# A change to a kernel

A Trainium2 kernel in raw Bass. Each change is traced through the code before it is run; then its result is given, and at the end why.

## The inputs

From the reference program:

~~~python
D_MODEL = 1024
BATCH = 1
SEQ = 1024
DEPTH = 1
SB_HEADS = 8
SB_HEAD_DIM = 64
SB_WIDTH = SB_HEADS * SB_HEAD_DIM
Q_BLOCK = 128
SGU_GROUPS = 8
SGU_GROUP_DIM = 64
SGU_WIDTH = SGU_GROUPS * SGU_GROUP_DIM
CHUNK = 128
IN_SPLITS = (SB_WIDTH, SB_WIDTH, SB_WIDTH, SGU_WIDTH, SGU_WIDTH, D_MODEL, D_MODEL)
IN_WIDTH = sum(IN_SPLITS)
N_GROUPS = 4
EXPERTS_PER_GROUP = 8
N_EXPERTS = N_GROUPS * EXPERTS_PER_GROUP
TOP_K = 2
EXPERT_FF = 512
MOE_BLOCK = 128
PLE_DIM = 256
EPS = 1e-6
kernel_name = "hybrid_stickbreak_sgu_hmoe_trunk"
_drawn_inputs = setup_inputs
def setup_inputs(seed: int = 0) -> dict:
    key = jax.random.key(seed)
    ks = jax.random.split(key, 24)
    f32 = jnp.float32
    nrm = lambda k, shape, scale: jax.random.normal(k, shape, f32) * scale
    gain = lambda k, shape: 1.0 + 0.01 * jax.random.normal(k, shape, f32)
    L, D = DEPTH, D_MODEL
    return {
        "x": nrm(ks[0], (BATCH, SEQ, D), 1.0),
        "p": nrm(ks[1], (DEPTH, BATCH, SEQ, PLE_DIM), 1.0),
        "norm_mix": gain(ks[2], (L, D)),
        "w_in": nrm(ks[3], (L, D, IN_WIDTH), D ** -0.5),
        "q_norm": gain(ks[4], (L, SB_HEAD_DIM)),
        "k_norm": gain(ks[5], (L, SB_HEAD_DIM)),
        "sgu_norm": gain(ks[6], (L, SGU_WIDTH)),
        "w_spatial": nrm(ks[7], (L, SGU_GROUPS, CHUNK, CHUNK), CHUNK ** -0.5),
        "b_spatial": gain(ks[8], (L, SGU_GROUPS, CHUNK)),
        "w_up_a": nrm(ks[9], (L, SB_WIDTH, D), SB_WIDTH ** -0.5),
        "w_up_b": nrm(ks[10], (L, SGU_WIDTH, D), SGU_WIDTH ** -0.5),
        "w_out": nrm(ks[11], (L, D, D), D ** -0.5),
        "norm_ffn": gain(ks[12], (L, D)),
        "w_group_router": nrm(ks[13], (L, D, N_GROUPS), D ** -0.5),
        "b_group_router": nrm(ks[14], (L, N_GROUPS), 0.01),
        "w_expert_router": nrm(ks[15], (L, D, N_EXPERTS), D ** -0.5),
        "b_expert_router": nrm(ks[16], (L, N_EXPERTS), 0.01),
        "w_expert_in": nrm(ks[17], (L, N_EXPERTS, D, 2 * EXPERT_FF), D ** -0.5),
        "w_expert_out": nrm(ks[18], (L, N_EXPERTS, EXPERT_FF, D), EXPERT_FF ** -0.5),
        "norm_ple": gain(ks[19], (L, D)),
        "w_ple_gate": nrm(ks[20], (L, D, D), D ** -0.5),
        "w_ple_proj": nrm(ks[21], (L, PLE_DIM, D), PLE_DIM ** -0.5),
    }
def setup_inputs(seed=0):
    import zlib
    import numpy as np
    out = dict(_drawn_inputs(seed))
    spreads = {}
    factors = {'norm_mix': 3.616,
     'q_norm': 95.167,
     'k_norm': 31.635,
     'sgu_norm': 33.829,
     'b_spatial': 20.025,
     'norm_ffn': 9.516,
     'b_group_router': 26.126,
     'b_expert_router': 19.694,
     'norm_ple': 200.0,
     'p': 6.103,
     'w_ple_gate': 8.0,
     'w_ple_proj': 6.106}
    for name, (base, spread) in spreads.items():
        noise = np.random.default_rng([zlib.crc32(name.encode()), seed]).standard_normal(out[name].shape)
        drawn = base * np.exp(spread * noise) if base else spread * noise
        out[name] = __import__('jax').numpy.asarray(drawn.astype(out[name].dtype))
    for name, factor in factors.items():
        out[name] = (out[name] * factor).astype(out[name].dtype)
    return out
~~~

## The kernel

This version passes the check below. Parts that the changes do not touch are left out, as marked.

~~~python
import math
from contextlib import ExitStack
import concourse.bass as bass
from concourse import mybir
F32 = mybir.dt.float32
F32R = mybir.dt.float32r
I32 = mybir.dt.int32
BF16 = mybir.dt.bfloat16
ALU = mybir.AluOpType
ACT = mybir.ActivationFunctionType
AX = mybir.AxisListType
P = 128
D = 1024
T = 1024
KT = D // P
TT = T // P
HALF = 512
HEADS, HD = 8, 64
PAIRS = HEADS // 2
SBW = HEADS * HD
GROUPS, GD = 8, 64
NG, EPG = 4, 8
NE = NG * EPG
FF = 512
PLE = 256
EPS = 1e-6
PARTS = ((0, 0), (0, 1), (1, 0))
# ... lines 28 to 30 left out
UP_STEPS = [(0, 0), (1, 0), (0, 1), (1, 1)] + [(p, h) for p in range(2, KT) for h in range(2)]
# ... lines 32 to 40 left out
def constants(nc, pool, c, c_set, made):
    ident, ones, below, eps, headones, hide = (c[name] for name in ("ident", "ones", "below", "eps", "headones", "hide"))
# ... lines 43 to 65 left out
def front(nc, c, io, dr, keep, ctx, block):
    sem = lambda name: ctx.enter_context(nc.semaphore("a_" + name))
    taken = [0]
    def sb(name, shape):
        words = -(-shape[-1] // 8) * 8
        taken[0] += words
        return keep["small"]("a_" + name, taken[0] - words, shape)
# ... lines 73 to 77 left out
    at = lambda name, kb, shape, dt=F32: keep["at"]("a_" + name, STREAM_KB + kb, shape, dt)
    hT = [at("hT0", 0, [P, KT, T], F32R), at("hT1", 32, [P, KT, T], F32R)]
# ... lines 80 to 127 left out
    def parts(g):
# ... lines 129 to 151 left out
    N = len(units)
# ... lines 153 to 155 left out
    LEAD, TURN = 1, 3
# ... lines 157 to 176 left out
    def _(sp):
# ... lines 178 to 234 left out
    def _(pool):
# ... lines 236 to 247 left out
    def _(act):
# ... lines 249 to 355 left out
        for s in range(N + LEAD + TURN + 1):
# ... lines 357 to 363 left out
            pair = s - (N + LEAD)
# ... lines 365 to 370 left out
    def _(dve):
        link = Chain(dve, dve_step)
# ... lines 373 to 437 left out
        def norm_qk(m):
            i, kind, half = m // 4, m // 2 % 2, m % 2
# ... lines 440 to 475 left out
        for s in range(N + LEAD + TURN + 1):
# ... lines 477 to 484 left out
            pair = s - (N + LEAD)
# ... lines 486 to 490 left out
    def _(pe):
        def turn(src, h, to):
            for j in range(4):
                ins = nc.tensor.transpose(to[:, j * P:(j + 1) * P], src[:, (4 * h + j) * P:(4 * h + j + 1) * P], c["ident"])
# ... lines 495 to 501 left out
        def product(to, operands, first=True, last=True):
# ... lines 503 to 537 left out
        def piece(n, to, kts, first=True, last=True):
            g, half = 8 + (n - U0) // 2, n % 2
# ... lines 540 to 546 left out
        def mix(m):
            i, half = divmod(m, 2)
# ... lines 549 to 581 left out
        def scores(n, step):
# ... lines 583 to 590 left out
            for h in range(2):
                rows = slice(h * HD, (h + 1) * HD)
# ... lines 593 to 603 left out
                    ins = nc.tensor.transpose(bank[4 + G % 3][:, (j % 4) * P:(j % 4 + 1) * P], beta[m % 3][h][:, j * P:(j + 1) * P], c["ident"])
# ... lines 605 to 640 left out
                values(m)
    sems = {"ssq_done": ssq_done, "srt_done": srt_done, "hn_done": hn_done, "hn_turned": hn_turned, "hn_hi": hT_hi, "hn_lo": hT_lo,
            "gain_in": gain_in, "x_in": x_in, "o_done": o_done}
    return {"sems": sems, "early_o": early_o, "ready": {"piece": (proj, NP), "scores": (squashed, 2 * csum[N]), "values": (pv_done, N), "gates": (gate_staged, N),
# ... lines 645 to 662 stand in the diff
EARLY = 5
HIGHS = 16
EMBED = 1 + ALONE
PK = PLE // P
NW = KT + PK
def unit_of(G):
    return max(u for u in range(NU) if GRAN0[u] <= G)
def rank_of(u, side):
    kind, i = UNITS[u]
    if kind == "plain":
        return None
    if kind == "one":
        if i == 0:
            return None
# ... lines 677 to 683 stand in the diff
def load_granule(sp, io, keep, G, experts=None):
# ... lines 685 to 691 stand in the diff
        i = G - NGRAN
        source = (io["w_ple_proj"][0] if i == 0 else io["w_ple_gate"][0, 2 * (i - 1) * P:2 * i * P, :]).rearrange("(p k) n -> p k n", p=P)
    sp.dma_start(keep["ring"][G % RING][:, :, :], source).then_inc(keep["ring_in"][G % RING], 16)
def ring_landed(eng, keep, G):
    eng.wait_ge(keep["ring_in"][G % RING], 16 * (G // RING + 1))
def high_slot(h, j):
    return (WKT * (h + 1) + j) % HIGHS
def unit_of_one(h):
    return UNITS.index(("one", h)) if h < EMBED else NU
def high_part(act, keep, h, j):
    G = GRAN0[unit_of_one(h)] + j // 2
    ring_landed(act, keep, G)
    old = WKT * h + j - HIGHS
    if old >= 0:
        act.wait_ge(keep["freed"], GRAN0[unit_of_one(old // WKT)] + old % WKT // 2 + 1)
    keep["nc"].scalar.copy(keep["hi"][:, high_slot(h, j), :], keep["ring"][G % RING][:, j % 2, :]).then_inc(keep["w_hi"], 1)
def low_part(eng, ns, keep, h, j, made):
    G = GRAN0[unit_of_one(h)] + j // 2
    eng.wait_ge(keep["w_hi"], WKT * h + j + 1)
    ns.tensor_tensor(keep["lo"][G % RING][:, j % 2, :], keep["ring"][G % RING][:, j % 2, :],
                     keep["hi"][:, high_slot(h, j), :].bitcast(F32), ALU.subtract).then_inc(made, 1)
def gather_rows(keep, dr):
    keep["nc"].gpsimd.indirect_dma_start(out=keep["xg"][:, :], out_offset=None, in_=dr["h2"],
                                         in_offset=bass.IndirectOffsetOnAxis(ap=keep["idx_x"][:, 0:1], axis=0),
                                         bounds_check=T - 1, oob_is_err=False).then_inc(keep["xg_in"], 16)
def load_up(sp, io, keep, f, slot, landed):
    for i, w in enumerate((io["w_up_a"], io["w_up_b"])):
        sp.dma_start(keep["stream"][:, 4 + slot, i * HALF:(i + 1) * HALF].rearrange("p (k n) -> p k n", k=4),
                     w[0, :, f * P:(f + 1) * P].rearrange("(k p) n -> p k n", p=P)).then_inc(landed, 16)
def load_gates(sp, dr, keep, n):
    p, half = UP_STEPS[n]
# ... lines 723 to 725 left out
def merge_and_route(nc, c, io, dr, keep, behind, ctx, block):
    sb = lambda name, shape, dt=F32: ctx.enter_context(nc.sbuf_tensor("m_" + name, shape, dt))
    at = lambda name, kb, shape, dt=F32: keep["at"]("m_" + name, kb, shape, dt)
    sem = lambda name: ctx.enter_context(nc.semaphore("m_" + name))
# ... lines 730 to 758 left out
    gain_in, x_in, ssq_done, srt_done = (behind["sems"][name] for name in ("gain_in", "x_in", "ssq_done", "srt_done"))
# ... lines 760 to 765 left out
    hi, lo = keep["o_hi"], keep["o_lo"]
    OPARTS = 2 * 2 * PAIRS + EARLY_O
    up = sem("up"); dve_step = sem("dve_step"); gated = sem("gated"); m_sum = sem("m_sum"); m_hi = sem("m_hi"); m_done = sem("m_done")
    out = sem("out"); x1_done = sem("x1_done"); h2_done = sem("h2_done")
# ... lines 770 to 776 stand in the diff
    first_row = sb("first_row", [P, 1], I32)
    word = sb("word", [P, 2 * TT], I32); piece_i = sb("piece_i", [P, 2, 2 * TT], I32); piece = sb("piece", [P, 2, 2 * TT])
    gmax = sb("gmax", [P, TT, 1]); g_oh = sb("g_oh", [P, NG]); best = sb("best", [P, 1])
    sel = small("sel", GE); esel = sb("esel", [P, 2, EPG]); pick = sb("pick", [P, 2, EPG])
    emax = [sb(f"emax{i}", [P, TT]) for i in range(2)]
    hot = small("hot", [P, 2, NE]); both = small("both", [P, 2, NE]); acc = small("acc", [P, 2, NE])
    key = small("key", [P, 1, NE]); keyed = small("keyed", [P, 2, NE]); code = sb("code", [P, 2]); code_i = sb("code_i", [P, 2], I32)
    part_i = sb("part_i", [P, 4], I32); part = sb("part", [P, 4])
    e_back = sb("e_back", [P, NE]); rank_key = sb("rank_key", [P, NE]); top = sb("top", [P, NE]); top_i = sb("top_i", [P, NE], I32)
    low5 = sb("low5", [P, NE], I32); sorted_en = sb("sorted_en", [P, 2, NE]); alone_en = sb("alone_en", [P, 2, ROUNDS - 1, 2])
    sorted_e, sorted_n = sorted_en[:, 0, :], sorted_en[:, 1, :]
# ... lines 788 to 794 left out
    r_const = sem("r_const"); cols_set = sem("cols_set"); both_done = sem("both_done"); ranked = sem("ranked"); placed = sem("placed"); tabled = sem("tabled")
# ... lines 796 to 824 left out
    def place(dve, link, t):
        dve.wait_ge(ranked, t + 1)
        link(nc.vector.tensor_tensor(key[:, 0, :], psR[:, 0:NE], e_first[:, 0, :], ALU.add))
        link(nc.vector.tensor_tensor(keyed[:, :, :], hot[:, :, :], key[:, :, :].to_broadcast([P, 2, NE]), ALU.mult))
        link(nc.vector.tensor_reduce(code[:, :], keyed[:, :, :], AX.X, ALU.add))
        link(nc.vector.tensor_copy(code_i[:, :], code[:, :]))
        link(nc.vector.tensor_scalar(part_i[:, 0:2], code_i[:, :], 6, None, ALU.arith_shift_right))
        link(nc.vector.tensor_scalar(part_i[:, 2:4], code_i[:, :], TILE - 1, None, ALU.bitwise_and))
        link(nc.vector.tensor_copy(part[:, :], part_i[:, :]))
        if t >= 1:
            dve.wait_ge(tabled, t)
        for i in range(2):
            nc.vector.tensor_scalar(col_of[:, i, :], cols[:, :], part[:, i:i + 1], None, ALU.is_equal)
        for i in range(2):
            for n in range(2):
                ins = nc.vector.tensor_scalar(place_of[:, 2 * i + n, :], places[:, :], part[:, 2 + i:3 + i],
                                              piece[:, n, 2 * t + i:2 * t + i + 1], ALU.is_equal, ALU.mult)
        ins.then_inc(placed, 1)
# ... lines 843 to 845 left out
    def sort_experts(dve, link):
# ... lines 847 to 856 left out
        link(nc.vector.tensor_scalar(low5[:, :], top_i[:, :], NE - 1, None, ALU.bitwise_and))
        link(nc.vector.tensor_scalar(top_i[:, :], top_i[:, :], 5, None, ALU.arith_shift_right))
        link(nc.vector.tensor_scalar(sorted_e, low5[:, :], -1.0, float(NE - 1), ALU.mult, ALU.add))
        nc.vector.tensor_copy(keep["order"][:, :], sorted_e).then_inc(keep["order_kept"], 1)
        link(nc.vector.tensor_copy(sorted_n, top_i[:, :]))
        few = ALONE // 4
        link(nc.vector.tensor_copy(alone_en[:, :, 0::2, 0], sorted_en[:, :, few:ALONE // 2]))
# ... lines 864 to 873 stand in the diff
        link(nc.vector.memset(cum[:, 0:1], 0.0))
        link(nc.vector.tensor_tensor_scan(cum[:, 1:NU + 1], c["ones"][:, 0:NU], most[:, :], 0.0, ALU.mult, ALU.add))
        nc.vector.tensor_copy(keep["cum"][:, :], cum[:, :]).then_inc(keep["plan_kept"], 1)
        nc.vector.tensor_scalar(keep["last"][:, 0:NU], cum[:, 1:NU + 1], -1.0, None, ALU.add).then_inc(keep["plan_kept"], 1)
        nc.vector.tensor_scalar(keep["last"][:, NU:], cum[:, NU:], -2.0, None, ALU.add).then_inc(keep["plan_kept"], 1)
    def columns_of_blocks(dve, link):
# ... lines 880 to 888 stand in the diff
        link(nc.vector.tensor_tensor(offset[:, 0, :], offset[:, 0, :], strides[:, :], ALU.mult))
        link(nc.vector.tensor_tensor(col0[:, :, :], col0[:, :, :], offset[:, :, :].to_broadcast([P, 2, NU]), ALU.add))
        link(nc.vector.tensor_tensor(col0[:, :, :], col0[:, :, :], inside[:, :, :].to_broadcast([P, 2, NU]), ALU.mult))
        link(nc.vector.tensor_reduce(bcol[:, :], col0[:, :, :], AX.X, ALU.add))
        for s in range(2):
            nc.vector.tensor_scalar(spread[:, s, :], c["ident"][:, 0:NBLK], bcol[:, s:s + 1], None, ALU.mult).then_inc(cols_spread, 1)
# ... lines 895 to 897 left out
    def keep_tables(dve):
        dve.wait_ge(tabled, TT)
        nc.vector.tensor_copy(tabT[:, :, :], psTab[:, 0:CH * TILE].rearrange("p (c n) -> p c n", c=CH)).then_inc(tab_kept, 1)
# ... lines 901 to 904 left out
    def rows_of_blocks(dve):
        x_rows, y_rows = (keep["rows"][:, i, :] for i in range(2))
        dve.wait_ge(rows_made, 2)
        nc.vector.tensor_scalar(y_rows, psTab[:, TILE:TILE + NBLK], -1.0, float(2 * T), ALU.mult, ALU.add).then_inc(keep["rows_kept"], 1)
# ... lines 909 to 924 left out
        nc.scalar.activation(e_exp[:, :], e_sum[:, :], ACT.Exp).then_inc(d_exp, 1)
    def routing_constants():
        iota = lambda out, pattern, base, mult: nc.gpsimd.iota(out, pattern, base=base, channel_multiplier=mult,
                                                               allow_small_or_imprecise_dtypes=True).then_inc(r_const, 1)
# ... lines 929 to 936 stand in the diff
        iota(word[:, :], [[-2 * P, TT], [-1, 2]], 2 * T, -2)
        iota(blk[:, :], [[0, 1]], 0, 1)
        iota(e_back[:, :], [[-1, NE]], NE - 1, 0)
        steps_of = strides[:, :].rearrange("p (m i) -> p m i", i=3)
        iota(steps_of[:, :, 0:2], [[0, ROUNDS], [0, 2]], 2, 0)
        iota(steps_of[:, :, 2:3], [[0, ROUNDS], [0, 1]], 1, 0)
# ... lines 943 to 956 left out
    def up_ready(eng, p):
        if p < len(EARLY_UPS):
            eng.wait_ge(*behind["up_split"][p])
# ... lines 960 to 976 left out
    def _(sp):
# ... lines 978 to 1034 left out
    def _(pool):
# ... lines 1036 to 1045 left out
    def _(act):
# ... lines 1047 to 1066 left out
        for n in range(2 * KT):
            p, half = UP_STEPS[n]
# ... lines 1069 to 1108 left out
    def _(dve):
        link = Chain(dve, dve_step)
# ... lines 1111 to 1120 left out
        def merge(n, first=(), second=()):
            p, half = UP_STEPS[n]
# ... lines 1123 to 1156 left out
        merge(2 * KT - 1, (0, 1), (3,))
        for g in range(4, 8):
            low_w(g)
        dve.wait_ge(gain_in, GAINS + 16)
# ... lines 1161 to 1167 stand in the diff
            dve.wait_ge(signal, 1)
        link(nc.vector.memset(acc[:, 0, :], 0.0))
        link(nc.vector.tensor_scalar(piece_i[:, 1, :], word[:, :], TILE - 1, None, ALU.bitwise_and))
        link(nc.vector.tensor_tensor(piece_i[:, 0, :], word[:, :], piece_i[:, 1, :], ALU.subtract))
# ... lines 1172 to 1213 left out
    def _(pe):
        for n in range(2 * KT):
            p, half = UP_STEPS[n]
# ... lines 1217 to 1221 left out
            for i in (1, 0):
                if n == 0 and i == 0:
                    pe.wait_ge(*behind["ready"]["gates"])
                steps = [(k, a, b) for k in range(PAIRS) for a, b in PARTS]
# ... lines 1226 to 1255 left out
                    ins = nc.tensor.transpose(psT[h][:, k * P:(k + 1) * P], x1[:, t % 2, (4 * h + k) * P:(4 * h + k + 1) * P], c["ident"])
# ... lines 1257 to 1305 left out
        half = lambda s: slice(s * TILE, (s + 1) * TILE)
        for s in range(2):
            nc.tensor.matmul(psTab[half(s), 0:1], tabT[:, 0, :], c["ident"][:, s:s + 1], start=True, stop=True).then_inc(first_made, 1)
# ... lines 1309 to 1312 left out
    def columns_turned(pe):
        pe.wait_ge(cols_spread, 2)
        nc.tensor.matmul(psR[:, 0:2 * NBLK], c["ones"], spread.rearrange("p s b -> p (s b)"), start=True, stop=True).then_inc(cols_turned, 1)
    def rows_turned(pe):
# ... lines 1317 to 1322 left out
    return {**behind["sems"], "columns_turned": columns_turned, "rows_turned": rows_turned, "gated": gated, "p_hi": hi, "p_lo": lo, "p_turned": turned}
def experts_and_embedding(nc, c, io, dr, keep, sems, ctx, block):
    sb = lambda name, shape, dt=F32: ctx.enter_context(nc.sbuf_tensor("e_" + name, shape, dt))
    at = lambda name, kb, shape, dt=F32: keep["at"]("e_" + name, kb, shape, dt)
    sem = lambda name: ctx.enter_context(nc.semaphore("e_" + name))
    FK = FF // P
    HELD = 6
    EARLY_KT = 6
    AHEAD = 5
    ring, hi, lo = keep["ring"], keep["hi"], keep["lo"]
    idx_x, xg = keep["idx_x"], keep["xg"]
    idx_y = sb("idx_y", [P, 1], I32)
    rows = keep["rows"]
    xT = at("xT", 20, [P, KT, P])
    xS = [at("x0", 20, [P, KT, P], F32R), at("x1", 24, [P, KT, P], F32R)]
    sil = at("sil", 28, [P, FF]); hid = at("hid", 30, [P, FF])
    hT = at("hT", 32, [P, FK, P])
    hS = [at("h0", 32, [P, FK, P], F32R), at("h1", 34, [P, FK, P], F32R)]
    y = at("y", 36, [P, D])
    psX, psY = keep["banks"][6:8], keep["banks"][0:2]
    psG, psU = keep["banks"][2:4]
    psH = [keep["banks"][4 + i][:, 0:2 * P] for i in range(2)]
    held = sem("held")
    freed, w_hi, w_lo = keep["freed"], keep["w_hi"], keep["w_lo"]
    idx_set, xg_in = keep["idx_set"], keep["xg_in"]
    idy_set = sem("idy_set"); y_out = sem("y_out"); y_free = keep["y_free"]
    x_turned = keep["x_turned"]; x_act = sem("x_act"); x_dve = sem("x_dve"); gate_done = sem("gate_done"); up_done = sem("up_done")
    silu = sem("silu"); h_done = sem("h_done"); h_turned = sem("h_turned"); h_act = sem("h_act"); h_dve = sem("h_dve")
    y_done = sem("y_done"); y_act = keep["y_act"]; y_dve = keep["y_dve"]
# ... lines 1352 to 1369 left out
    gain_in, ssq_done, srt_done, hn_done, hn_turned, hn_hi, hn_lo, o_done, gated, p_hi, p_lo, p_turned = (sems[name] for name in (
# ... lines 1371 to 1373 left out
    ROWS = [2 * 16 * TT // 2] * 2 + [0] * (XR - 2)
    x_in = sems["x_in"] + [own(f"x_in{i}") for i in range(2, XR)]
    ys_in = [own(f"ys_in{i}") for i in range(2)]; o_out = [own(f"o_out{i}") for i in range(XR)]
    embedded = own("embedded"); emb_kept = own("emb_kept")
# ... lines 1378 to 1383 stand in the diff
        return eng.value_load(keep["cum"][0:1, u:u + 1], min_val=u, max_val=MAXB)
    def last_block(eng, u):
        return eng.value_load(keep["last"][0:1, u:u + 1], min_val=u, max_val=MAXB - 1)
    def but_last(eng, u, body):
        first, last = first_block(eng, u), last_block(eng, u)
        with eng.If(last > first):
            with eng.Fori(first, last) as g:
                body(g)
        return last
    kind_of = lambda u: UNITS[u][0] if u < NU else None
    def load_when_free(sp, G, es):
# ... lines 1395 to 1401 stand in the diff
        sp.wait_ge(order_kept, 1)
        for u in range(FIXED, NU):
            sides = 1 if kind_of(u) == "one" else 2
            es = [sp.value_load(keep["order"][0:1, r:r + 1], min_val=0, max_val=NE - 1) for r in [rank_of(u, s) for s in range(sides)]]
            for G in range(GRAN0[u], GRAN0[u + 1]):
                load_when_free(sp, G, es)
            if u == FIXED:
                sp.wait_ge(freed, GRAN0[1])
                sp.wait_ge(rows_kept, 2)
                sp.dma_start(pt[:, :, :], io["p"][0, 0].rearrange("(t p) n -> p t n", p=P)).then_inc(pt_in, 16)
        for G in range(NGRAN, NGRAN + NW // 2):
            load_when_free(sp, G, None)
            if G == NGRAN + 1:
                sp.wait_ge(freed, GRAN0[NU - 1] + 2)
                sp.dma_start(gain[:, :], io["norm_ple"].to_broadcast([P, D])).then_inc(gain_in, 16)
        sp.wait_ge(freed, GRAN0[NU - 1] + 6)
# ... lines 1418 to 1441 left out
    def _(pool):
        def gather(g):
            pool.wait_ge(idx_set, g + 1)
            pool.sem_inc(held, 1)
            gather_rows(keep, dr)
        def stored(g):
            pool.wait_ge(y_out, 16 * g)
            pool.sem_inc(y_free, 1)
        def scatter(g):
            pool.wait_ge(idy_set, g + 1)
            pool.wait_ge(y_act, g + 2)
            pool.wait_ge(y_dve, g + 2)
            pool.sem_inc(held, 1)
            nc.gpsimd.indirect_dma_start(out=dr["ys"], out_offset=bass.IndirectOffsetOnAxis(ap=idx_y[:, 0:1], axis=0),
                                         in_=y[:, :], in_offset=None, bounds_check=2 * T - 1, oob_is_err=False).then_inc(y_out, 16)
# ... lines 1457 to 1461 left out
        last = last_block(pool, NU - 1)
# ... lines 1463 to 1467 left out
        for g in (before_last, last):
            stored(g)
            scatter(g)
        pool.wait_ge(y_out, 16 * last + 16)
        pool.sem_inc(all_out, 1)
    @block.scalar
# ... lines 1474 to 1480 stand in the diff
                    nc.scalar.copy(xT[:, 4 * i:4 * i + 4, :], four(psX[i])).then_inc(x_act, 1)
            else:
                for i in range(2):
                    nc.scalar.copy(xS[0][:, 4 * i:4 * i + 4, :], four(psX[i])).then_inc(x_act, 1)
            for work, numbers in between:
                work(numbers)
            act.wait_ge(rows_kept, 2)
            nc.scalar.copy(idx_x[:, :], rows[:, 0, bass.ds(g + 1, 1)]).then_inc(idx_set, 1)
        def highs(u, js):
            if kind_of(u) == "one":
                for j in js:
                    high_part(act, keep, UNITS[u][1], j)
        def high_p(numbers):
            for i in numbers:
                act.wait_ge(p_turned, TURNED + i + 1)
                nc.scalar.copy(pS[0][:, 2 * i:2 * i + 2], psX[i % 2][:, :].rearrange("p (t k n) -> p t k n", t=2, k=PK)).then_inc(p_hi, 1)
# ... lines 1497 to 1499 left out
        def step(g, kind, after, between=()):
            act.wait_ge(gate_done, 2 * g + 2)
            nc.scalar.activation(sil[:, :], psG[:, :], ACT.Silu).then_inc(silu, 1)
            if kind != "one":
                act.wait_ge(h_turned, 2 * g + 1)
                nc.scalar.copy(hT[:, 0:2, :], two(psH[0])).then_inc(h_act, 2)
            else:
                for i in range(2):
                    act.wait_ge(h_turned, 2 * g + i + 1)
                    nc.scalar.copy(hS[0][:, 2 * i:2 * i + 2, :], two(psH[i])).then_inc(h_act, 1)
            if after:
                high_x(g + 1, after)
            for work, numbers in between:
                work(numbers)
            act.wait_ge(y_done, 4 * g + 2)
            act.sem_inc(held, 1)
# ... lines 1516 to 1529 stand in the diff
        def keep_embedding(i):
            t, n = divmod(i, 2)
            act.wait_ge(embedded, i + 1)
            nc.scalar.copy(emb[t][:, n * HALF:(n + 1) * HALF], psE[i % 4][:, :]).then_inc(emb_kept, 1)
        def square(t):
# ... lines 1535 to 1539 left out
            nc.scalar.activation(srt[:, t:t + 1], ssq[:, t:t + 1], ACT.Sqrt, bias=c["eps"], scale=1.0 / D).then_inc(srt_done, 1)
        def high(t):
            for h in range(2):
                act.wait_ge(hn_turned, HALVES + 2 * t + h + 1)
                nc.scalar.copy(hnS[0][t % 2][:, 4 * h:4 * h + 4, :], four(psT[h])).then_inc(hn_hi, 1)
# ... lines 1545 to 1561 left out
                high(t)
            if t + 1 < TT:
                square(t + 1)
            if t >= 1:
                sigmoid(t - 1)
# ... lines 1567 to 1573 stand in the diff
                for i in range(2):
                    dve.wait_ge(x_act, 2 * g + i + 1)
                    dve.sem_inc(x_dve, 1)
            else:
                for i in range(2):
                    dve.wait_ge(x_act, 2 * g + i + 1)
                    nc.vector.tensor_tensor(xS[1][:, 4 * i:4 * i + 4, :], four(psX[i]), xS[0][:, 4 * i:4 * i + 4, :].bitcast(F32),
                                            ALU.subtract).then_inc(x_dve, 1)
        def lows(u, js):
            if kind_of(u) == "one":
                for j in js:
                    low_part(dve, nc.vector, keep, UNITS[u][1], j, w_lo)
# ... lines 1586 to 1593 left out
        def step(g, kind, after, between=()):
            dve.wait_ge(silu, g + 1)
            dve.wait_ge(up_done, 2 * g + 2)
            for i in range(2):
                fcols = slice(i * 2 * P, (i + 1) * 2 * P)
                nc.vector.tensor_tensor(hid[:, fcols], sil[:, fcols], psU[:, fcols], ALU.mult).then_inc(h_done, 1)
            if kind != "one":
                dve.wait_ge(h_turned, 2 * g + 2)
                nc.vector.tensor_copy(hT[:, 2:4, :], two(psH[1])).then_inc(h_dve, 2)
            else:
                for i in range(2):
                    dve.wait_ge(h_act, 2 * g + i + 1)
                    nc.vector.tensor_tensor(hS[1][:, 2 * i:2 * i + 2, :], two(psH[i]), hS[0][:, 2 * i:2 * i + 2, :].bitcast(F32),
                                            ALU.subtract).then_inc(h_dve, 1)
            if after:
                low_x(g + 1, after)
            for work, numbers in between:
                work(numbers)
# ... lines 1612 to 1624 stand in the diff
        link = Chain(dve, dve_step)
        def sum_experts(t):
            dve.wait_ge(ys_in[t % 2], 16 * (t // 2 + 1))
            dve.wait_ge(x_in[t % XR], ROWS[t % XR] + 16 * (t // XR + 1))
            x = xs[:, t % XR]
# ... lines 1630 to 1655 left out
        for t in range(TT + 1):
# ... lines 1657 to 1661 left out
                norm(t + 1)
            if t >= 1:
                finish(t - 1)
            if t + 2 < TT:
# ... lines 1666 to 1676 stand in the diff
            pe.wait_ge(h_done, 2 * g + i + 1)
            for k in range(2 * i, 2 * i + 2):
                ins = nc.tensor.transpose(psH[i][:, k % 2 * P:(k % 2 + 1) * P], hid[:, rows_of_tile(k)], c["ident"])
                if free and k == 0:
                    ins.then_inc(freed, free)
            ins.then_inc(h_turned, 1)
        def turn_hidden(g, free, more):
# ... lines 1684 to 1689 left out
        def behind(free):
            nc.tensor.matmul(psH[0][:, 0:1], c["ident"], c["ones"][:, 0:1], start=True, stop=True).then_inc(freed, free)
        def turn_p(i):
# ... lines 1693 to 1695 left out
                pe.wait_ge(p_lo, OLO + i - 1)
            for m in range(2 * PK):
                t, k = 2 * i + m // PK, m % PK
                ins = nc.tensor.transpose(psX[i % 2][:, m * P:(m + 1) * P], pt[:, t, rows_of_tile(k)], c["ident"])
# ... lines 1700 to 1705 stand in the diff
                return nc.tensor.matmul(bank[:, :], xT[:, k, :], weights(k, fcols), start=(k == 0), stop=(k == KT - 1))
            sems["columns_turned"](pe)
            pe.wait_ge(x_act, 2 * g + 2)
            for k in range(KT):
                if k % 2 == 0:
                    ring_landed(pe, keep, GRAN0[u] + k // 2)
                ins = gate_or_up(psG, k, slice(0, FF))
                if k == KT - 1:
                    ins.then_inc(gate_done, 2)
                if k < HELD:
                    ins = gate_or_up(psU, k, slice(FF, 2 * FF))
                    if final and k % 2 == 1:
                        ins.then_inc(freed, 1)
                if k == 0:
                    sems["rows_turned"](pe)
            for k in range(HELD, KT):
                ins = gate_or_up(psU, k, slice(FF, 2 * FF))
            ins.then_inc(up_done, 2)
            turn_hidden(g, 1 if final else 0, more)
            pe.wait_ge(y_act, g + 1)
            pe.wait_ge(y_dve, g + 1)
            pe.wait_ge(h_act, 2 * g + 2)
            for k in range(FK):
                if k == 2:
                    pe.wait_ge(h_dve, 2 * g + 2)
                if k % 2 == 0:
                    ring_landed(pe, keep, GRAN0[u] + (KT + k) // 2)
                for n in range(2):
                    ins = nc.tensor.matmul(psY[n][:, :], hT[:, k, :], weights(KT + k, slice(n * HALF, (n + 1) * HALF)),
                                           start=(k == 0), stop=(k == FK - 1))
                    if k == FK - 1:
                        ins.then_inc(y_done, 2)
# ... lines 1738 to 1741 left out
        def block_of_two(u, g, final, more):
            def up(k):
                G = two_granules(u, k // 2)
# ... lines 1745 to 1748 left out
            for k in range(KT):
                G = two_granules(u, k // 2)
# ... lines 1751 to 1769 left out
            for k in range(FK):
                G = two_granules(u, (KT + k) // 2)
# ... lines 1772 to 1789 left out
        def block_of_one(u, g, final, more):
            h = UNITS[u][1]
            def weights(j, part, fcols):
                G = GRAN0[u] + j // 2
                return (hi[:, high_slot(h, j), fcols], lo[G % RING][:, j % 2, fcols])[part]
# ... lines 1795 to 1802 left out
            for k in range(KT):
                parts_made(k)
                ins = gate_or_up(psG, k, slice(0, FF))
                if k == KT - 1:
                    ins.then_inc(gate_done, 2)
                if k < HELD:
                    ins = gate_or_up(psU, k, slice(FF, 2 * FF))
                    if final and k % 2 == 1:
                        ins.then_inc(freed, 1)
            for k in range(HELD, KT):
                ins = gate_or_up(psU, k, slice(FF, 2 * FF))
            ins.then_inc(up_done, 2)
            turn_hidden(g, 1 if final else 0, more)
            pe.wait_ge(y_act, g + 1)
            pe.wait_ge(y_dve, g + 1)
            for i in range(FK // 2):
                for parts in (PARTS[:2], PARTS[2:]):
                    if parts == PARTS[:2]:
                        pe.wait_ge(h_act, 2 * g + i + 1)
                    else:
                        pe.wait_ge(h_dve, 2 * g + i + 1)
                    for n in range(2):
                        for k in range(2 * i, 2 * i + 2):
                            parts_made(KT + k)
                            for a, b in parts:
                                last = i == FK // 2 - 1 and parts == PARTS[2:] and k == FK - 1
                                ins = nc.tensor.matmul(psY[n][:, :], hS[a][:, k, :], weights(KT + k, b, slice(n * HALF, (n + 1) * HALF)),
                                                       start=(k == 0 and (a, b) == PARTS[0]), stop=last)
                                if last:
                                    ins.then_inc(y_done, 2)
                if final and i == 0:
                    ins.then_inc(freed, 1)
            if final:
# ... lines 1836 to 1846 stand in the diff
        def ple_made(j):
            pe.wait_ge(w_lo, WKT * EMBED + j + 1)
        def turn(t):
            pe.wait_ge(hn_done, TILES + t + 1)
# ... lines 1851 to 1854 left out
                    ins = nc.tensor.transpose(psT[h][:, k * P:(k + 1) * P], hn[:, t % 2, rows_of_tile(4 * h + k)], c["ident"])
# ... lines 1856 to 1867 left out
        for i in range(2 * TT):
            t, n = divmod(i, 2)
            if i == 2:
                pe.wait_ge(y_act, last + 2)
                pe.wait_ge(y_dve, last + 2)
# ... lines 1873 to 1876 left out
            steps = [(k, a, b) for k in range(PK) for a, b in PARTS]
# ... lines 1878 to 1893 left out
def trunk_layer(nc, io):
    with ExitStack() as ctx:
        scratch = lambda name, shape, dt=F32: nc.dram_tensor("d_" + name, shape, dt, kind="Internal").ap()
        sb = lambda name, shape, dt=F32: ctx.enter_context(nc.sbuf_tensor("k_" + name, shape, dt))
# ... lines 1898 to 1905 left out
        keep = {"w": sb("w", [P, 2, TT]), "last": sb("last", [P, NU + 1], I32), "cum": sb("cum", [P, NU + 1], I32),
                "rows": sb("rows", [P, 2, NBLK], I32), "order": sb("order", [P, NE], I32), "idx_x": sb("idx_x", [P, 1], I32), "nc": nc}
        lasting = {name: sb(name, [P, P]) for name in ("ident", "ones", "below")} | {"eps": sb("eps", [P, 1])}
# ... lines 1909 to 1913 left out
        keep["at"] = lambda name, kb, shape, dt=F32: nc.alloc_sbuf_tensor_at(name, shape, dt, offset=first + int(kb * 1024))
# ... lines 1915 to 1926 left out
        keep["banks"] = [ctx.enter_context(nc.psum_tensor(f"k_bank{i}", [P, HALF], F32)) for i in range(8)]
        with nc.Block() as block:
            behind = front(nc, c, io, dr, keep, ctx, block)
            sems = merge_and_route(nc, c, io, dr, keep, behind, ctx, block)
            experts_and_embedding(nc, c, io, dr, keep, sems, ctx, block)
def kernel(**inputs):
# ... lines 1933 to 1937 left out
    io = {name: nc.dram_tensor(name, a.shape, mybir.dt.from_np(a.dtype), kind="ExternalInput").ap() for name, a in arrays.items()}
    io["out"] = nc.dram_tensor("out", [1, T, D], F32, kind="ExternalOutput").ap()
# ... lines 1940 to 1942 left out
~~~

## The check

Each version is built for the chip and then run in the instruction-level simulator with its race detector on. The run must end, and the outputs must be finite and agree with the reference within bounds. A version can fail by a data race, a semaphore race, a deadlock, NaN or inf, wrong values, a read of memory that it has not written, or a refusal by the build. The simulator fills memory that was never written with NaN and refuses most reads of bytes that still belong to an earlier tile. The race detector takes semaphore waits and drains, with what follows from them, as order. Queue order serves between TensorE's matmuls and transposes, except in the row-tile case below; on another engine it does not order a compute instruction's write after an earlier compute instruction's read, whatever the distance. It also counts as data races, when nothing orders them, two engines on one PSUM bank and 32-partition quadrant, reads included; two matmuls from different row tiles of one tiling mode into one bank and quadrant; and two Pool instructions in which different Q7 cores both read or both write the same 16 partitions, the cores being counted from each operand's start partition. A wait on an engine's compute instruction covers its earlier compute instructions. Most reads of SBUF or PSUM bytes last written under another tensor's name are refused, padding included.

## Change 1, to the kernel above

~~~diff
--- before.py
+++ after.py
@@ -645,18 +645,20 @@
                       "turned": (turned, gsum[N])},
             "o_done": (o_done, TT), "up_parts": [parts(NGR + i) for i in range(len(EARLY_UPS))],
             "up_split": [(lo_pool, NGR + i - 8 + 2) for i in range(len(EARLY_UPS))]}
-TILE = 64
+TILE, NARROW = 64, 32
 ECOLS = T // TILE
 NCOL = NE * ECOLS
 FIXED, ALONE, PAIRED = 2, 14, 8
-UNITS = [("two", i // 3) if i % 3 == 2 else ("one", 2 * (i // 3) + i % 3 - 1) if i else ("plain", 0) for i in range(3 * (FIXED + ALONE) // 2)]
+UNITS = [(("narrow", "two")[i // 3 % 2], i // 3) if i % 3 == 2 else ("one", 2 * (i // 3) + i % 3 - 1) if i else ("plain", 0)
+         for i in range(3 * (FIXED + ALONE) // 2)]
 NU = len(UNITS)
 ROUNDS = NU // 3
 MAXB = 50
 NBLK = MAXB + 2
-STEPS_B = T // P
+STEPS_B = T // P + 1
 WKT = KT + FF // P
-GRAN0 = [sum(WKT if kind == "two" else WKT // 2 for kind, _ in UNITS[:u]) for u in range(NU + 1)]
+PAIR_KINDS = ("two", "narrow")
+GRAN0 = [sum(WKT if kind in PAIR_KINDS else WKT // 2 for kind, _ in UNITS[:u]) for u in range(NU + 1)]
 NGRAN = GRAN0[NU]
 RING_KB = [176, 184, 0, 8, 40] + list(range(48, 112, 8))
 RING = len(RING_KB)
@@ -677,7 +679,8 @@
         m, second = divmod(i - 1, 2)
         larger = ALONE // 4 + m // 2 if m % 2 == 0 else m // 2
         return ALONE - 1 - larger if second else larger
-    return ALONE + 2 * i + side
+    pair = i // 2 + (PAIRED // 2 if kind == "narrow" else 0)
+    return ALONE + 2 * pair + side
 OB_SLOT = 8
 def rows_of_tile(k):
     return slice(k // 2 * 2 * P + k % 2, (k // 2 + 1) * 2 * P, 2)
@@ -685,7 +688,7 @@
     if G < NGRAN:
         u = unit_of(G)
         i = G - GRAN0[u]
-        e, j = (experts[0], i) if UNITS[u][0] != "two" else (experts[i % 2], i // 2)
+        e, j = (experts[0], i) if UNITS[u][0] not in PAIR_KINDS else (experts[i % 2], i // 2)
         w, j = (io["w_expert_in"], j) if j < KT // 2 else (io["w_expert_out"], j - KT // 2)
         source = w[0, bass.ds(e, 1), 2 * j * P:(2 * j + 2) * P, :].rearrange("o (p k) n -> p (o k) n", p=P)
     else:
@@ -770,7 +773,7 @@
     turned = sem("turned"); h2T_done = sem("h2T_done"); logits = sem("logits")
     x1_out = [sem(f"x1_out{i}") for i in range(2)]; h2_out = sem("h2_out")
     G8 = [P, TT, NG]; GE = [P, NG, EPG]
-    w4 = sb("w4", [P, NG]); w8 = sb("w8", [P, EPG]); thr = at("thr", 194.75, [P, NU, STEPS_B]); e_first = sb("e_first", [P, 1, NE])
+    w4 = sb("w4", [P, NG]); w8 = sb("w8", [P, EPG]); thr = at("thr", 194.625, [P, NU, STEPS_B]); e_first = sb("e_first", [P, 1, NE])
     places = at("places", 198.5, [P, TILE])
     CH = NCOL // P
     tabT = at("tabT", 192, [P, CH, TILE]); is_col = at("is_col", 193, [P, CH, 2 * NBLK]); col_no = sb("col_no", [P, CH])
@@ -864,10 +867,14 @@
         link(nc.vector.tensor_copy(alone_en[:, :, 1::2, 0], sorted_en[:, :, 0:few]))
         link(nc.vector.tensor_copy(alone_en[:, :, 0::2, 1], sorted_en[:, :, ALONE // 2:ALONE - few][:, :, ::-1]))
         link(nc.vector.tensor_copy(alone_en[:, :, 1::2, 1], sorted_en[:, :, ALONE - few:ALONE][:, :, ::-1]))
+    def pairs_by_round(ranked, side):
+        return ranked[:, ALONE:ALONE + 2 * PAIRED].rearrange("p (h m i) -> p m h i", h=2, i=2)[:, :, ::-1, side]
+    def pairs_of(by_round):
+        return by_round[:, :, 2].rearrange("p (m h) -> p m h", h=2)
     def blocks_of_units(dve, link):
         by_round = tokens_of[:, :, 0].rearrange("p (m i) -> p m i", i=3)
         link(nc.vector.tensor_copy(by_round[:, 1:, 0:2], alone_en[:, 1]))
-        link(nc.vector.tensor_copy(by_round[:, :, 2:3], sorted_n[:, ALONE:ALONE + 2 * PAIRED].rearrange("p (m i) -> p m i", i=2)[:, :, 0:1]))
+        link(nc.vector.tensor_copy(pairs_of(by_round), pairs_by_round(sorted_n, 0)))
         link(nc.vector.tensor_tensor(over, tokens_of[:, :, :].to_broadcast([P, NU, STEPS_B]), thr[:, :, :], ALU.is_gt))
         link(nc.vector.tensor_reduce(most[:, :], over, AX.X, ALU.add))
         link(nc.vector.tensor_scalar(most[:, :], most[:, :], 1.0, None, ALU.max))
@@ -880,9 +887,8 @@
         for s in range(2):
             by_round = col0[:, s, :].rearrange("p (m i) -> p m i", i=3)
             alone = alone_en[:, 0]
-            paired = sorted_e[:, ALONE:ALONE + 2 * PAIRED].rearrange("p (m i) -> p m i", i=2)[:, :, s:s + 1]
             link(nc.vector.tensor_scalar(by_round[:, 1:, 0:2], alone, float(ECOLS), float(s), ALU.mult, ALU.add))
-            link(nc.vector.tensor_scalar(by_round[:, :, 2:3], paired, float(ECOLS), None, ALU.mult))
+            link(nc.vector.tensor_scalar(pairs_of(by_round), pairs_by_round(sorted_e, s), float(ECOLS), None, ALU.mult))
         link(nc.vector.tensor_scalar(passed[:, :], cum[:, :], blk[:, :], None, ALU.is_le))
         link(nc.vector.tensor_tensor(inside[:, 0, :], passed[:, 0:NU], passed[:, 1:NU + 1], ALU.subtract))
         link(nc.vector.tensor_scalar(offset[:, 0, :], cum[:, 0:NU], blk[:, :], -1.0, ALU.subtract, ALU.mult))
@@ -929,8 +935,11 @@
         iota(w4[:, :], [[-1, NG]], NG, 0)
         iota(w8[:, :], [[-1, EPG]], EPG, 0)
         by_round = thr[:, :, :].rearrange("p (m i) n -> p m i n", i=3)
-        iota(by_round[:, :, 0:2, :], [[0, ROUNDS], [0, 2], [P, STEPS_B]], 0, 0)
-        iota(by_round[:, :, 2:3, :], [[0, ROUNDS], [0, 1], [TILE, STEPS_B]], 0, 0)
+        iota(by_round[:, 1:, 0:2, :], [[0, ROUNDS - 1], [0, 2], [P, STEPS_B]], 0, 0)
+        for odd in range(2):
+            iota(by_round[:, odd::2, 2, :], [[0, ROUNDS // 2], [TILE, STEPS_B]], (odd - 1) * NARROW, 0)
+        iota(thr[:, 0, :], [[P, STEPS_B]], -TILE, 0)
+        iota(thr[:, 1, :], [[P, STEPS_B]], 0, 0)
         iota(e_first[:, 0, :], [[T, NE]], 0, 0)
         iota(places[:, :], [[1, TILE]], 0, 0)
         iota(col_no[:, :], [[P, CH]], 0, 1)
@@ -1161,7 +1170,7 @@
         dve.wait_ge(wr_in, 80)
         nc.vector.tensor_tensor(wr[:, :, :], wr[:, :, :], gainT[:, :].rearrange("p (k n) -> p k n", n=1).to_broadcast([P, KT, NR]),
                                 ALU.mult).then_inc(wr_scaled, 1)
-        dve.wait_ge(r_const, 14)
+        dve.wait_ge(r_const, 17)
         dve.wait_ge(cols_set, 1)
         for signal in (keep["y_free"], keep["y_act"], keep["y_dve"]):
             nc.vector.memset(best[:, :], 0.0).then_inc(signal, 1)
@@ -1378,6 +1387,8 @@
     dve_step = own("dve_step"); x2_done = own("x2_done"); sig_done = own("sig_done"); e_done = own("e_done")
     token_rows = lambda a, t: a[t * P:(t + 1) * P, :]
     side = lambda s: slice(s * TILE, (s + 1) * TILE)
+    QUARTER = FF // 2
+    gate_and_up = lambda a, s: a.rearrange("p (w f) -> p w f", w=2)[:, :, s * QUARTER:(s + 1) * QUARTER]
     four = lambda bank: bank[:, :].rearrange("p (k n) -> p k n", k=4)
     two = lambda bank: bank[:, :].rearrange("p (k n) -> p k n", k=2)
     def first_block(eng, u):
@@ -1395,7 +1406,7 @@
         if G >= RING:
             old = G - RING
             u = unit_of(old)
-            sp.wait_ge(freed, old + 1 if kind_of(u) != "two" else GRAN0[u] + ((old - GRAN0[u]) // 2 + 1) * 2)
+            sp.wait_ge(freed, old + 1 if kind_of(u) not in PAIR_KINDS else GRAN0[u] + ((old - GRAN0[u]) // 2 + 1) * 2)
         load_granule(sp, io, keep, G, es)
     @block.sync
     def _(sp):
@@ -1474,7 +1485,7 @@
     def _(act):
         def high_x(g, kind, between=()):
             act.wait_ge(x_turned, g + 1)
-            if kind == "two":
+            if kind in PAIR_KINDS:
                 nc.scalar.copy(xT[:, 0:4, :], four(psX[0])).then_inc(x_act, 2)
             elif kind == "plain":
                 for i in range(2):
@@ -1516,14 +1527,32 @@
             act.wait_ge(y_free, g + 1)
             nc.scalar.copy(idx_y[:, :], rows[:, 1, bass.ds(g, 1)]).then_inc(idy_set, 1)
             nc.scalar.copy(y[:, 0:HALF], psY[0][:, :]).then_inc(y_act, 1)
+        def slim_step(g, after, between):
+            act.wait_ge(gate_done, 2 * g + 2)
+            nc.scalar.activation(sil[:, 0:QUARTER], psG[:, 0:QUARTER], ACT.Silu).then_inc(silu, 1)
+            act.wait_ge(h_turned, 2 * g + 1)
+            nc.scalar.copy(hT[:, 0, :], psH[0][:, 0:P]).then_inc(h_act, 2)
+            high_x(g + 1, after)
+            for work, numbers in between:
+                work(numbers)
+            act.wait_ge(y_done, 4 * g + 4)
+            act.sem_inc(held, 1)
+            act.wait_ge(y_free, g + 1)
+            nc.scalar.copy(idx_y[:, :], rows[:, 1, bass.ds(g, 1)]).then_inc(idy_set, 1)
+            nc.scalar.copy(y[:, 0:HALF], psY[0][:, :]).then_inc(y_act, 1)
         high_x(0, kind_of(0), [(lambda js: highs(1, js), range(4))])
         highs(1, range(4, AHEAD))
         act.wait_ge(plan_kept, 3)
         for u in range(NU):
-            last = but_last(act, u, lambda g: step(g, kind_of(u), kind_of(u)))
+            kind = kind_of(u)
+            last = but_last(act, u, lambda g: step(g, kind, kind))
             if u < NU - 1:
                 ahead = AHEAD if u == 0 else 0
-                step(last, kind_of(u), kind_of(u + 1), [(lambda js: highs(u + 1, js), range(ahead, max(ahead, EARLY_KT)))])
+                between = [(lambda js: highs(u + 1, js), range(ahead, max(ahead, EARLY_KT)))]
+                if kind in ("plain", "narrow"):
+                    slim_step(last, kind_of(u + 1), between)
+                else:
+                    step(last, kind, kind_of(u + 1), between)
                 highs(u + 1, range(max(ahead, EARLY_KT), WKT))
             else:
                 step(last, kind_of(u), None, [(high_p, range(2)), (high_embed, range(PK + 2)), (high_p, range(2, 4))])
@@ -1567,7 +1596,7 @@
     @block.vector
     def _(dve):
         def low_x(g, kind):
-            if kind == "two":
+            if kind in PAIR_KINDS:
                 dve.wait_ge(x_turned, g + 1)
                 nc.vector.tensor_copy(xT[:, 4:8, :], four(psX[1])).then_inc(x_dve, 2)
             elif kind == "plain":
@@ -1612,13 +1641,34 @@
             dve.wait_ge(y_done, 4 * g + 4)
             dve.wait_ge(y_free, g + 1)
             nc.vector.tensor_copy(y[:, HALF:D], psY[1][:, :]).then_inc(y_dve, 1)
+        def slim_step(g, kind, after, between):
+            dve.wait_ge(silu, g + 1)
+            dve.wait_ge(up_done, 2 * g + 2)
+            nc.vector.tensor_tensor(hid[:, 0:QUARTER], sil[:, 0:QUARTER], psG[:, QUARTER:FF], ALU.mult).then_inc(h_done, 2)
+            dve.wait_ge(h_turned, 2 * g + 2)
+            nc.vector.tensor_copy(hT[:, 1, :], psH[1][:, 0:P]).then_inc(h_dve, 2)
+            low_x(g + 1, after)
+            for work, numbers in between:
+                work(numbers)
+            dve.wait_ge(y_done, 4 * g + 4)
+            dve.wait_ge(y_act, g + 2)
+            rows_of = [slice(0, TILE)] if kind == "plain" else [slice(0, NARROW), slice(TILE, TILE + NARROW)]
+            for r in rows_of:
+                n = r.stop - r.start
+                ins = nc.vector.tensor_copy(y[r, HALF:D], psY[0][r.stop:r.stop + n, :])
+            ins.then_inc(y_dve, 1)
         low_x(0, kind_of(0))
         lows(1, range(AHEAD))
         for u in range(NU):
-            last = but_last(dve, u, lambda g: step(g, kind_of(u), kind_of(u)))
+            kind = kind_of(u)
+            last = but_last(dve, u, lambda g: step(g, kind, kind))
             if u < NU - 1:
                 ahead = AHEAD if u == 0 else 0
-                step(last, kind_of(u), kind_of(u + 1), [(lambda js: lows(u + 1, js), range(ahead, max(ahead, EARLY_KT)))])
+                between = [(lambda js: lows(u + 1, js), range(ahead, max(ahead, EARLY_KT)))]
+                if kind in ("plain", "narrow"):
+                    slim_step(last, kind, kind_of(u + 1), between)
+                else:
+                    step(last, kind, kind_of(u + 1), between)
                 lows(u + 1, range(max(ahead, EARLY_KT), WKT))
             else:
                 step(last, kind_of(u), None, [(low_p, range(2)), (low_embed, range(PK + 2)), (low_p, range(2, 4))])
@@ -1666,11 +1716,13 @@
                 sum_experts(t + 2)
     @block.tensor
     def _(pe):
-        def turn_x(g, half):
+        def turn_x(g, half, free=0):
             if half == 0:
                 pe.wait_ge(xg_in, 16 * g + 16)
             for k in range(4 * half, 4 * half + 4):
                 ins = nc.tensor.transpose(psX[k // 4][:, (k % 4) * P:(k % 4 + 1) * P], xg[:, rows_of_tile(k)], c["ident"])
+                if free and k == 0:
+                    ins.then_inc(freed, free)
             if half == 1:
                 ins.then_inc(x_turned, 1)
         def turn_h(g, i, free):
@@ -1700,6 +1752,57 @@
             ins.then_inc(p_turned, 1)
         def two_granules(u, i):
             return [GRAN0[u] + 2 * i + s for s in range(2)]
+        def slim_block(u, g):
+            if kind_of(u) == "plain":
+                n_experts, rows_each = 1, TILE
+            else:
+                n_experts, rows_each = 2, NARROW
+            granule = lambda e, j: GRAN0[u] + (j // 2) * n_experts + e
+            weights = lambda e, j: ring[granule(e, j) % RING][:, j % 2, :]
+            parts = [(e, n) for e in range(n_experts) for n in range(2)]
+            place = lambda i: slice(i * rows_each, (i + 1) * rows_each)
+            def landed(j):
+                if j % 2 == 0:
+                    for e in range(n_experts):
+                        ring_landed(pe, keep, granule(e, j))
+            if kind_of(u) == "plain":
+                sems["columns_turned"](pe)
+            else:
+                pe.wait_ge(x_dve, 2 * g + 2)
+            pe.wait_ge(x_act, 2 * g + 2)
+            for k in range(KT):
+                landed(k)
+                for i, (e, n) in enumerate(parts):
+                    ins = nc.tensor.matmul(psG[place(i), :].rearrange("p (w f) -> p w f", w=2), xT[:, k, e * TILE:e * TILE + rows_each],
+                                           gate_and_up(weights(e, k), n), start=(k == 0), stop=(k == KT - 1))
+                    if k == KT - 1 and i == 0:
+                        ins.then_inc(up_done, 2)
+                    elif k % 2 == 1 and k < KT - 1 and n == 1:
+                        ins.then_inc(freed, 1)
+                if k == 0 and kind_of(u) == "plain":
+                    sems["rows_turned"](pe)
+            ins.then_inc(gate_done, 2)
+            for i in range(2):
+                turn_x(g + 1, i, n_experts if i == 0 else 0)
+                pe.wait_ge(h_done, 2 * g + i + 1)
+                nc.tensor.transpose(psH[i][:, 0:P], hid[:, rows_of_tile(i)], c["ident"]).then_inc(h_turned, 1)
+            pe.wait_ge(y_act, g + 1)
+            pe.wait_ge(y_dve, g + 1)
+            pe.wait_ge(h_act, 2 * g + 2)
+            steps = [(i, h) for i in range(2) for h in range(2)]
+            for i, h in steps:
+                k = 2 * h + i
+                if (i, h) == (1, 0):
+                    pe.wait_ge(h_dve, 2 * g + 2)
+                landed(KT + k)
+                for q, (e, n) in enumerate(parts):
+                    ins = nc.tensor.matmul(psY[0][place(q), :], hT[:, i, place(2 * e + h)], weights(e, KT + k)[:, n * HALF:(n + 1) * HALF],
+                                           start=((i, h) == steps[0]), stop=((i, h) == steps[-1]))
+                    if (i, h) == steps[-1] and q >= len(parts) - 2:
+                        ins.then_inc(y_done, 2)
+                    elif (i, h) == (1, 0) and n == 1:
+                        ins.then_inc(freed, 1)
+            behind(n_experts)
         def block_of_plain(u, g, final, more):
             weights = lambda j, cols: ring[(GRAN0[u] + j // 2) % RING][:, j % 2, cols]
             def gate_or_up(bank, k, fcols):
@@ -1836,11 +1939,14 @@
                 behind(1)
         pe.wait_ge(plan_kept, 3)
         pe.wait_ge(idx_set, 1)
-        bodies = {"plain": block_of_plain, "one": block_of_one, "two": block_of_two}
+        bodies = {"plain": block_of_plain, "one": block_of_one, "two": block_of_two, "narrow": block_of_two}
         for u in range(NU):
             body = bodies[kind_of(u)]
             last = but_last(pe, u, lambda g: body(u, g, False, True))
-            body(u, last, True, u + 1 < NU)
+            if kind_of(u) in ("plain", "narrow"):
+                slim_block(u, last)
+            else:
+                body(u, last, True, u + 1 < NU)
         def ple(j, part, n):
             cols = slice(n * HALF, (n + 1) * HALF)
             return hi[:, high_slot(EMBED, j), cols] if part == 0 else lo[(NGRAN + j // 2) % RING][:, j % 2, cols]
~~~

### Trace

1. Hunks in order.
- Constants: adds `NARROW`, a "narrow" kind at even pair rounds, `STEPS_B` 8→9, `PAIR_KINDS` in `GRAN0`.
- `rank_of`, `load_granule`: new pair numbering; narrow loads as two.
- `thr` moves to 194.625 KB. `pairs_by_round`/`pairs_of` fill `tokens_of` and `col0`.
- Iotas for `thr`; `r_const` wait 14→17. `gate_and_up`; ring wait for pairs.
- ACT: `high_x` kinds and `slim_step` (`sil`, `hT`, `y`). DVE: `low_x` and `slim_step` (`hid`, `hT`, `y`, reading bank `psY[0]`).
- PE: `turn_x` with `free`; `slim_block` (`psG`, `psH`, `psY[0]`, `freed`, `up_done`, `gate_done`, `y_done`); dispatch of the last block.

2. Units. `NU` = 24, `ROUNDS` = 8. Units 2, 8, 14, 20 are narrow; 5, 11, 17, 23 are two. `rank_of` gives narrow i=0,2,4,6 pairs 4..7 and two i=1,3,5,7 pairs 0..3. `pairs_by_round` splits as (h m i), reverses h, so round 2m gets pair 4+m and round 2m+1 gets pair m. Both `sorted_n` and `sorted_e` go through it; numbering agrees. Input and output are both [P,4,2].

3. Space of `thr`. `CH` = 512/128 = 4. `is_col` is 4·104·4 = 1664 B from 193 KB, ending at 194.625 KB. `thr` is 24·9·4 = 864 B, ending at 195.46875 KB; the old one ended at 195.5 KB. It fits exactly behind `is_col`. The definition of `over` is left out, so its size cannot be checked.

4. Threshold values. Narrow: -32, 32, 96...; 32 tokens give 1 block, 50 give 2, 100 give 3, the last holding at most 32. Two: 0, 64, 128.... Unit 0: -64, 64, 192...; 64 tokens give 1 block, 100 give 2, the last holding at most 64. Nine steps reach 960 for unit 0, enough for T. The iotas cover rounds 1..7 alone, both pair parities, unit 0 and unit 1: 5 instead of 2, so 14+3 = 17. All start on partition 0 and write distinct elements.

5. Is the slim mapping right? Plain: part n writes `psG` rows 64n..64n+63 with gate columns 256n.. and up columns 256n... Then `hid[:, 0:QUARTER]` = silu·up, and `rows_of_tile(i)` for i=0,1 takes even or odd features below 256. `hT[:, i, place(2*e+h)]` on partition p is feature 256h+2p+i. Weight k=2h+i sits in granule 4+h, half i, whose row is also 256h+2p+i. Narrow: parts are 32 rows each at 0, 32, 64, 96, with `xT` columns e·64..e·64+31. Equal.

6. Output. `psY[0]` quarter q=2e+n holds output half n. ACT copies all rows to `y[:, 0:HALF]`, right for rows 64e..64e+31. DVE takes partitions 32:64 to 0:32 and 96:128 to 64:96; for plain, 64:128 to 0:64. Each is a single PSUM input and an SBUF output. Matmuls have K=128, so one row tile, and start partitions are multiples of 32; N = 512 fits one bank.

7. `start` flags. The Trainium skill's PSUM page says `first_mm` clears the bank on the quadrants written. Parts occupy disjoint quadrants, so interleaved groups do not clear each other.

8. `freed`. Plain: k=1,3,5 give 3, `turn_x` 1, step (1,0) 1, `behind` 1: 6 granules. Narrow: 6+2+2+2 = 12. At (1,0), h=0 has used both i halves, so granule 4 is really free. The `turn_x` increment comes after all k=7 matmuls in TensorE order. `behind` writes `psH[0]` after `pe.wait_ge(h_act, 2 * g + 2)`, so ACT has read it.

9. `psG` and the handover. ACT waits `gate_done` 2g+2, placed on the last part; DVE waits `silu`, so it reads `psG` after ACT is done, closing a conflict on that bank. `up_done` comes on part 0 of k=7, early, but `silu` covers the rest. `h_done` +2 serves both PE waits. `psG` is rewritten only after `h_done`.

10. `psY[0]` with two readers. DVE has `dve.wait_ge(y_act, g + 2)`; with the initial 1, that is ACT's copy of block g. The dropped `y_free` wait is implied, as ACT waited for it before that copy. `y_done` is 2+2 = 4 per block, and ACT waits 4g+4, so no half-finished quarter is read. PE waits `y_act` and `y_dve` before the next write. No race here.

11. `psX`, `xT`. PE waits `x_act` 2g+2, and `x_dve` for narrow, before `turn_x(g + 1, ...)` overwrites `psX`. For plain, ACT reads both halves, so `x_act` suffices. After `gate_done` no matmul reads `xT`, so `high_x` may overwrite it. `hT` is refilled only after the next `gate_done`.

12. Can the ring wait in a circle? ACT's `between` for a unit after narrow needs granules up to `GRAN0[u+1]+2`; their old ones are up to `GRAN0[u]+1`, freed at k=1. For unit 1, G ≤ 8 needs none. Of PE's remaining waits, `h_done`, `h_act` and `h_dve` are incremented before `between`. No circle.

13. Block count. More blocks come only for unit 0 above 64 tokens and narrow pairs above 32; from a minimum of 24, `MAXB` = 50 leaves ample room on ordinary counts.

14. Is all of `y` written before the first `scatter`? If unit 0 has one block, g=0 is slim: ACT writes `y[:, 0:HALF]`, DVE only `y[0:64, HALF:D]`. `y[64:128, HALF:D]` is then unwritten under this name as far as printed lines show, while the scatter names `in_=y[:, :]`. The indices there belong to an empty column: `y_rows` = 2T - 0 = 2048, above `bounds_check=2 * T - 1`, with `oob_is_err=False`, so these rows move no data. If unit 0 has more than 64 tokens, g=0 writes all of `y`. Later blocks find `y` filled by unit 1. Whether skipped rows count as read is not stated by the Trainium skill; this stays open.

15. Weighing. Arithmetic, counts and orders close. The riskiest new access is the scatter's reading of rows 64..127 of `y` at g=0, closed for data by the out-of-bounds indices. The unseen `over` is second. A pass is the likelier outcome; a refused read of unwritten bytes would be the first failure.

Verdict before the run: it passes the check (chance of passing: 63 in 100).

### Result

The version read memory that it had not written, or went out of bounds.

~~~text
RuntimeError: Attempt to read data for sbuf tensor e_y_8132 (id: 163) accessed memory that's potentially conflicting with
  - k_stream_49 (line 2020, 
~~~

## Trying a fix

Step 14 located this fault and left it open. The message's `e_y_8132` (id 163) is `y`; its unwritten rows 64 to 127 still belong to `k_stream_49`, where the message is cut. The repair must write them before the first scatter; `slim_step` already holds the needed waits.

~~~diff
--- before.py
+++ after.py
@@ -1653,4 +1653,6 @@
             dve.wait_ge(y_done, 4 * g + 4)
             dve.wait_ge(y_act, g + 2)
+            if kind == "plain":
+                nc.vector.memset(y[TILE:P, HALF:D], 0.0)
             rows_of = [slice(0, TILE)] if kind == "plain" else [slice(0, NARROW), slice(TILE, TILE + NARROW)]
             for r in rows_of:
~~~

The memset and the copies of the two engines now cover all of `y` at g=0. It follows the waits on `y_done` and `y_act`, so earlier scatters are finished, and the copy's `y_dve` increment covers it. No count or space changes. Narrow blocks come after unit 1, which fills `y`. The remaining risk is a later fault that this early stop hid, such as wrong values or a race in the narrow blocks. Chance of passing: 82 in 100.

The patched version passed the check.

The run confirms that filling these bytes ends the refusal, and the narrow pairs pass in the same run; the patched version was not run on a chip. The text before the patch says "its unwritten rows 64 to 127", but only their second half was unwritten, since ACT writes `y[:, 0:HALF]` on all rows. The patch gives the check the written bytes that it asks for, leaves the outputs as they were and keeps the whole change. It costs one DVE instruction, needed only when unit 0 has one block.

## Why change 1 failed

The rule comes from the check: most reads of bytes last written under another tensor's name are refused. The scatter's source is `in_=y[:, :]`, so the rule applies to every partition of the buffer. That the first scatter is the reader is likely: the printed part of the message does not name the instruction.

Before the change, the plain unit's block went through `step`, whose `nc.vector.tensor_copy(y[:, HALF:D], psY[1][:, :])` wrote the second half on all 128 partitions ahead of its `y_dve` increment.

The added values are only filler, because the rows of an empty column are dropped. On a chip the stale bytes would therefore reach no output, so likely only the checker objects (not run).

The trace in hindsight. Step 14 reached the place and left open whether rows with an out-of-range index count as read. The check had already answered in its own terms, and the instruction's source operand is all of `y`. The bounds test governs which rows land in `ys`, not the printed source pattern.

Step 14 called the bytes unwritten under this name but did not ask who held them before. `y = at("y", 36, [P, D])` is a fixed address in a region shared with earlier parts, so an earlier owner was to be expected.

Step 15 then ruled the access "closed for data by the out-of-bounds indices", which answers whether the values matter, and ranked a pass above the failure it had just described. The counts in steps 3, 4, 8 and 12 hold on recount, and the patched version passed with them unchanged.

To carry over. When a change narrows a write to a part of a buffer at a reused address, check that every later instruction naming the whole buffer, an indirect DMA with dropped rows included, finds all its bytes written under that name on the very first trip.
